# A change to a kernel

A Trainium2 kernel in raw Bass. Each change is traced through the code before it is run; then its result is given, and at the end why.

## The inputs

From the reference program:

~~~python
D_MODEL = 1024
BATCH = 1
SEQ = 1024
DEPTH = 1
MIX_WIDTH = D_MODEL
RWKV_WIDTH = MIX_WIDTH // 2
RWKV_HEAD_DIM = 64
RWKV_HEADS = RWKV_WIDTH // RWKV_HEAD_DIM
RWKV_DECAY_LORA = 64
RWKV_AAA_LORA = 64
RWKV_GATE_LORA = 128
RWKV_GN_EPS = 64e-5
GLA_WIDTH = MIX_WIDTH - RWKV_WIDTH
GLA_HEADS = 4
GLA_DV = GLA_WIDTH // GLA_HEADS
GLA_DK = GLA_DV // 2
GLA_KEY_WIDTH = GLA_HEADS * GLA_DK
GLA_GATE_LORA = 16
GLA_GATE_TEMP = 16.0
GLA_CHUNK = 64
CONV_WIDTH = 3
PLE_DIM = 256
D_FF = -(-8 * D_MODEL // (3 * 256)) * 256
NORM_EPS = 1e-6
RWKV_SPLITS = (RWKV_WIDTH, 2 * RWKV_WIDTH, 3 * RWKV_WIDTH,
               3 * RWKV_WIDTH + 2 * RWKV_DECAY_LORA,
               3 * RWKV_WIDTH + 2 * RWKV_DECAY_LORA + RWKV_AAA_LORA)
RWKV_IN_WIDTH = RWKV_SPLITS[-1] + RWKV_GATE_LORA
GLA_SPLITS = (2 * GLA_KEY_WIDTH + GLA_WIDTH, 2 * GLA_KEY_WIDTH + 2 * GLA_WIDTH)
GLA_IN_WIDTH = GLA_SPLITS[-1] + 2 * GLA_GATE_LORA
IN_WIDTH = RWKV_IN_WIDTH + GLA_IN_WIDTH
GRID_W = 64
def setup_inputs(seed=0):
    out = dict(first_inputs(seed))
    for name, value in second_inputs(seed + 1).items():
        if name != "x":
            out[name + "_2"] = value
    return out
def setup_inputs(seed=0):
    import zlib
    import numpy as np
    out = dict(_drawn_inputs(seed))
    spreads = {}
    factors = {'rwkv_ln_b': 5.857,
     'gla_a_up': 3.0,
     'ple_gate_b': 8.0,
     'ctx_2': 6.264,
     'c_ctx_2': 3.003,
     'b_ada_2': 3.407,
     'norm1_g_2': 8.0,
     'norm2_g_2': 22.074,
     'dw_bias_2': 36.919,
     'conv_ln_g_2': 51.803,
     'conv_ln_b_2': 47.371,
     'rpb_2': 25.1,
     'final_g_2': 21.769}
    for name, (base, spread) in spreads.items():
        noise = np.random.default_rng([zlib.crc32(name.encode()), seed]).standard_normal(out[name].shape)
        drawn = base * np.exp(spread * noise) if base else spread * noise
        out[name] = __import__('jax').numpy.asarray(drawn.astype(out[name].dtype))
    for name, factor in factors.items():
        out[name] = (out[name] * factor).astype(out[name].dtype)
    return out
~~~

## The kernel

This version passes the check below. Parts that the changes do not touch are left out, as marked.

~~~python
import math
from contextlib import ExitStack
import numpy as np
import concourse.bass as bass
from concourse import mybir
F32 = mybir.dt.float32
F32R = mybir.dt.float32r
ALU = mybir.AluOpType
ACTF = mybir.ActivationFunctionType
AX = mybir.AxisListType
PART = 128
TOK = 1024
# ... lines 13 to 21 left out
NSUB = 16
# ... lines 23 to 37 left out
def constants():
# ... lines 39 to 66 left out
    c["gram_mask"] = np.tile(m.reshape(CH, -1), (2, 1))
# ... lines 68 to 76 left out
    c["eye16"] = np.tile(np.eye(16, dtype=f).reshape(1, 1, 256), (32, 2, 1)).reshape(32, 512)
# ... lines 78 to 99 left out
    def one(self, *name):
        self.n += 1
        if name:
            self.at[name] = self.n
        return self.sem, self.step
# ... lines 105 to 113 left out
class Engine(Count):
    def __init__(self, nc, name, eng):
        super().__init__(nc, name, 1)
        self.queue, self.e, self.seen = eng, Mute(), {}
    def wait_ge(self, *marks):
        for counter, n in marks:
            if counter.real and n > self.seen.get(counter, 0):
                self.seen[counter] = n
                self.e.wait_ge(counter.sem, n * counter.step)
# ... lines 123 to 132 left out
def rep(ap, n):
    return ap.unsqueeze(1).to_broadcast([ap.shape[0], n] + list(ap.shape[1:]))
def rep_mid(ap, n):
    return ap.unsqueeze(2).to_broadcast([ap.shape[0], ap.shape[1], n, ap.shape[2]])
def rep_last(ap, n):
    return ap.to_broadcast([ap.shape[0], ap.shape[1], n])
H01 = [slice(0, 64), slice(64, 128)]
class Columns:
    def __init__(self):
        self.rows, self.at, self.n = [], {}, 0
    def add(self, name, ap2d):
        self.at[name] = self.n
        r = 0
        while r < ap2d.shape[0]:
            k = min(ap2d.shape[0] - r, PART - self.n % PART)
            self.rows.append((self.n, k, ap2d[r:r + k, :]))
            self.n += k
            r += k
class Kernel:
    def __init__(self, nc, ins, out):
        self.nc, self.i, self.out = nc, ins, out
        self.counters = []
        self.pe = self.engine("pe", nc.tensor)
        self.act = self.engine("act", nc.scalar)
        self.dve = self.engine("dve", nc.vector)
        self.pool = self.engine("pool", nc.gpsimd)
        self.sp = self.engine("sp", nc.sync)
        self.engines = (self.pe, self.act, self.dve, self.pool, self.sp)
        self.t_misc, self.t_h, self.t_st, self.t_in = (self.transfer(n) for n in ("t_misc", "t_h", "t_st", "t_in"))
        self.t_n, self.t_z, self.t_keep = (self.transfer(n) for n in ("t_n", "t_z", "t_keep"))
        self.t_k, self.t_r = ([self.transfer(f"{n}{k}") for k in range(8)] for n in ("t_k", "t_r"))
# ... lines 164 to 169 stand in the diff
        self.t_d = [self.transfer(f"t_d{n}") for n in range(2)]
        self.t_out = [self.transfer(f"t_out{n}") for n in range(2)]
        self.ps = nc.alloc_psum_tensor("ps", [PART, 8, HALF], F32)
        self.room, self.made, self.also = 0, 0, {}
        self.dram = {}
        for n, shape in (("h", (NBLK, PART, D)), ("rows", (4, D)), ("la", (NBLK, PART, 512)), ("sg", (2, NBLK + 1, PART, RW)), ("lo", (3, PART, TOK)),
                         ("nd", (2, LANES, PART, CH)), ("zd", (2, 8, 4, 2, 2, 16, 16)), ("v", (PART, 4, TOK)), ("y_gla", (PART, 4, TOK)),
                         ("rpb", (HEADS, RPB_R, GRID, PART))):
            self.dram[n] = nc.dram_tensor(f"{n}_dram", shape, F32, kind="Internal").ap()
    def engine(self, name, queue):
        e = Engine(self.nc, name, queue)
        self.counters.append(e)
        return e
    def transfer(self, name):
        t = Count(self.nc, name, 16)
        self.counters.append(t)
        return t
    def sb(self, name, shape, dt=F32):
        n = 4
        for s in shape[1:]:
            n *= s
        self.made += 1
        t = self.nc.alloc_sbuf_tensor_at(f"{name}_{self.made}", shape, dt, offset=self.base + self.room)
        self.room += -(-n // 32) * 32
        assert self.base + self.room <= self.nc.sbuf_usable_end, (name, self.room)
        return t
    def meet(self, me, name, *more):
        me.at["end", name] = me.n
# ... lines 198 to 221 left out
        i, sb = self.i, self.sb
# ... lines 223 to 250 left out
    def plan_block1(self):
        sb = self.sb
# ... lines 253 to 293 left out
        self.g_lal = [sb("g_lal", [PART, 2, 256], F32R) for k in range(2)]
        self.room = r6
        self.gsum_raw = sb("gsum_raw", [PART, 2 * GSLOT * CH])
        self.room = r2 + 4 * 4 * TOK
        self.g_E = [sb("g_E", [PART, 4, GSLOT, CH]) for k in range(2)]
        self.room = r3 + 75 * TOK + TOK // 2
        self.g_o = sb("g_o", [PART, 4, TOK])
        self.room = r3 + 17 * TOK * 4 + 256
        self.rp = sb("b_rp", [HEADS * RPB_R, PART])
        self.room = r3 + 64 * TOK - 4 * TOK
        self.g_tmp = sb("g_tmp", [PART, 2, TOK])
        self.room = r2
        self.rkv = sb("r_rkv", [PART, 12, TOK])
        r4 = self.room
        put = self.put
        self.rw = [[put(112 + 4 * k, "rwr", [PART, D]) for k in range(3)], [put(124 + 4 * k, "rwh", [PART, D], F32R) for k in range(2)],
                   [put(112 + 4 * k, "rwl", [PART, D], F32R) for k in range(3)]]
        self.r_zp = [put(132 + 4.03125 * k, "r_zp", [PART, TOK + 2]) for k in range(2)]
        self.r_sh = [put(140.0625, "r_sh", [PART, TOK]), put(196, "r_sh", [PART, TOK])]
        self.r_alo, self.r_aup = put(144.0625, "r_alo", [CH, TOK]), put(148.0625, "r_aup", [CH, RW])
        self.r_hsel, self.r_omka, self.eye = put(151, "r_hsel", [PART, 2]), put(151.0625, "r_omka", [PART, 4]), put(150.5, "eye", [PART, CH])
        self.bb, self.kk = put(152, "r_bb", [PART, 4, TOK]), put(168, "r_kk", [PART, 4, TOK])
        self.r_wlo, self.r_sglo, self.r_inv = put(152, "r_wlo", [PART, TOK]), put(160, "r_sglo", [PART, TOK]), put(164, "r_inv", [PART, TOK])
        self.r_w0, self.r_sg, self.r_wup = put(96, "r_w0", [PART, 2, RW]), [put(100 + 4 * k, "r_sg", [PART, 2, RW]) for k in range(2)], put(108, "r_wup", [PART, RW])
        self.r_kw = [put(100 + 4 * k, "r_wide", [PART, TOK]) for k in range(2)]
        self.r_t = [put(at, "r_t", [PART, TOK]) for at in (96, 108, 96, 196)]
        self.mod_rows = put(148.0625, "mod_rows", [DC, 4 * PART])
        self.VT = put(96, "s_VT", [PART, NSUB, 4, CH])
        self.room = self.r0 + 112 * 1024
# ... lines 323 to 329 stand in the diff
        self.room = self.r0 + 150 * 1024 + 800
        self.F, self.last = [sb("s_F", [PART, LANES, 1]) for k in range(3)], sb("s_last", [PART, LANES, 1])
        self.room = self.r0 + 32 * 1024
        self.AR, self.MM = ([sb(n, [PART, LANES, 2, CH]) for k in range(3)] for n in ("s_AR", "s_MM"))
        self.ZZ = [sb("s_ZZ", [PART, 4, 2, 2, CH]) for k in range(2)]
        self.room = self.r0 + 184 * 1024
        self.BKT, self.ZZ2, self.Z16 = [sb("s_BKT", [PART, LANES, 2, CH]) for k in range(3)], sb("s_ZZ2", [PART, LANES, 2, CH]), sb("s_Z16", [32, 2, 2, 16, 16])
        self.room = self.r0 + 16 * 1024
        self.NM, self.BK = [sb("s_NM", [PART, LANES, 2, CH]) for k in range(3)], sb("s_BK", [PART, LANES, 2, CH])
        self.r_sglo2, self.r_gup, self.r_hones = put(116, "r_sglo", [PART, TOK]), put(120, "r_gup", [PART, RW]), put(122, "r_hones", [PART, PART])
        self.r_hsel2, self.r_v = put(122.5, "r_hsel", [PART, 2]), put(168, "r_v", [PART, 4, TOK])
        self.r_sq, self.r_wide = [put(at, "r_sq", [PART, TOK]) for at in (124, 128)], [put(at, "r_wide", [PART, TOK]) for at in (112, 136)]
    def split_ring(self, name):
        return [[self.sb(name + part, [PART, D], F32 if part == "r" else F32R) for k in range(2)] for part in "rhl"]
    def put(self, kb, name, shape, dt=F32):
        self.room = self.r0 + int(1024 * kb)
        return self.sb(name, shape, dt)
    def plan_tail(self):
        put, wide, rows = self.put, [PART, DC, TOK], [PART, NBLK, D]
        hf, row = [PART, DC, HALF], [PART, D]
        self.o_w, self.o_wh, self.ys = put(32, "o_w", [PART, DC, D]), put(140, "o_wh", [PART, DC, D], F32R), put(172, "ys_h", wide, F32R)
        self.o_wl, self.ys_l = put(32, "o_wl", [PART, DC, D], F32R), put(0, "ys_l", wide, F32R)
        self.H = put(64, "H", rows)
        self.hn = [(put(96, "hn_h0", hf, F32R), put(112, "hn_l0", hf, F32R)), (put(32, "hn_h1", hf, F32R), put(48, "hn_l1", hf, F32R))]
        self.n_post, self.hs, self.n_pre = put(128, "n_post", row), put(132, "hs", row), put(136, "n_pre", row)
        self.hs4 = [put(188 + 4 * t, "hs4", row) for t in range(4)]
        self.fsum, self.act_g, self.act_h = put(0, "fsum", rows), put(128, "act_g", [PART, TOK]), put(132, "act_h", [PART, TOK])
        self.f1 = self.mlp_tiles(2, uw=156, uh=140, ul=156, dw=172, dl=172, dh=180, hh=188, hl=196)
# ... lines 358 to 473 left out
        sp, w = self.sp, blocks[j]
# ... lines 475 to 480 left out
        sp, w = self.sp, blocks[j]
# ... lines 482 to 503 left out
    def split_low(self, eng, tag, ring, blocks, j):
        n = blocks[j].shape[0] // PART * blocks[j].shape[1]
        eng.wait_ge(self.act[tag, "wh", j])
        if j >= 2:
            eng.wait_ge(self.pe[tag, j - 2])
        eng.e.tensor_tensor(ring[2][j % 2][:, 0:n], ring[0][j % 2][:, 0:n], ring[1][j % 2][:, 0:n].bitcast(F32), ALU.subtract) \
            .then_inc(*eng.one(tag, "wl", j))
# ... lines 511 to 571 left out
    def setup_sp(self):
        sp = self.sp
        sp.e.dma_start(self.ident[:], self.i["k_ident"]).then_inc(*self.t_misc.one("ident"))
        sp.wait_ge(self.dve["zeroed"])
        for at, k, src in self.columns.rows:
            sp.e.dma_start(self.rows[at % PART:at % PART + k, at // PART, 0:src.shape[1]], src).then_inc(*self.t_misc.one("rows"))
        self.meet(sp, "setup")
    def setup_pe(self):
        pe = self.pe
        pe.wait_ge(self.t_misc["rows"])
# ... lines 582 to 632 left out
    def gla_in_sp(self):
        sp, i, blocks = self.sp, self.i, self.gla_blocks()
# ... lines 635 to 641 left out
        for d in range(2):
            sp.e.dma_start(self.g_aup[16 * d:16 * d + 16, 256 * d:256 * d + 256], i["gla_a_up"][0, d]).then_inc(*self.t_misc.one())
            sp.e.dma_start(self.g_ab[:, 256 * d:256 * d + 256], i["gla_a_b"][0, d:d + 1, :].to_broadcast([PART, 256])) \
                .then_inc(*self.t_misc.one("g_ab"))
# ... lines 646 to 652 left out
        sp.e.dma_start(self.dram["rpb"].rearrange("h r q c -> (h r) q c"), rep(self.rp[:], GRID)).then_inc(*self.t_h.one("rpb"))
# ... lines 654 to 656 left out
        sp.e.dma_start(self.dram["la"].rearrange("n p c -> p n c"), self.g_la[:]).then_inc(*self.t_misc.one("la"))
        self.meet(sp, "gla_in", self.t_misc["la"], self.t_h["rpb"])
    def gla_in_pe(self):
        pe, blocks = self.pe, self.gla_blocks()
        def decays(t):
            pe.wait_ge(self.dve["alo"], self.t_misc["g_ab"], self.act["x_inv"])
# ... lines 663 to 666 left out
        after = {(j, 1): (lambda t=j - 2: decays(t)) for j in range(2, 6)}
        after[0, 1] = lambda: self.over_pe("x", NBLK, self.x_w[0][:].rearrange("p a b -> p (a b)"))
# ... lines 669 to 674 left out
    def gla_in_act(self):
# ... lines 676 to 685 left out
        act.e.activation(two(self.g_inv[:]), self.ps[:, 6:8, :], ACTF.Copy).then_inc(*act.one("x_inv"))
        act.wait_ge(act["cc"])
        hs = (slice(0, NBLK // 2), slice(NBLK // 2, NBLK))
        for j in range(13):
# ... lines 690 to 698 left out
            if j == 4:
                act.c.activation(self.g_qkv[:, 0:2, :], self.g_qkv[:, 0:2, :], ACTF.Copy, scale=CH ** -0.5).then_inc(*act.one())
# ... lines 701 to 711 left out
    def gla_in_dve(self):
# ... lines 713 to 726 left out
        for j in range(13):
# ... lines 728 to 734 left out
            to = self.g_alo[:] if j == 0 else z[:, 1:TOK + 1] if j < 9 else o[:]
            dve.c.tensor_tensor(two(to), self.bank2(j, rows), two(self.g_inv[0:rows]), ALU.mult).then_inc(*dve.one("g_read", j))
# ... lines 737 to 746 left out
            for t in (2 * j - 4, 2 * j - 3) if 2 <= j < 6 else ():
                dve.wait_ge(self.pe["g_la", t], self.t_misc["g_ab"])
# ... lines 749 to 761 left out
    def gla_scan_sp(self):
        sp, i, la = self.sp, self.i, self.dram["la"]
        sp.e.dma_start(self.g_eye[:], i["k_stack_eye"]).then_inc(*self.t_misc.one())
        sp.e.dma_start(self.gsum_raw[:], i["k_gsum"]).then_inc(*self.t_misc.one())
        sp.e.dma_start(self.gmask[:].rearrange("p a c -> p (a c)"), i["k_gla_mask"]).then_inc(*self.t_misc.one("gmask"))
# ... lines 767 to 797 left out
    def gla_scan_pe(self):
# ... lines 799 to 807 left out
        pe.wait_ge(act["gsum"], act["g_VT", 3], dve["g_VT", 7], self.t_misc["gmask"])
# ... lines 809 to 862 left out
    def gla_scan_act(self):
        pe, act, dve, ps = self.pe, self.act, self.dve, self.ps
        L = [slice(0, 2), slice(2, 4)]
        self.gla_high_act(0)
        act.wait_ge(self.t_misc["gmask"])
        self.part_act(self.gsum[:].rearrange("p a c -> p (a c)"), self.gsum_raw[:], "gsum")
        for b in range(4):
            act.wait_ge(pe["g_VT", b])
            act.e.activation(self.g_VT[:, 2 * b:2 * b + 2].rearrange("p c l v -> p (c l v)"), ps[:, b, :], ACTF.Copy).then_inc(*act.one("g_VT", b))
# ... lines 872 to 879 left out
        def keys(n, d):
            act.wait_ge(pe["g_sc", n, d])
            act.e.activation(self.g_KeT[n % 2][:, L[d]], ps[:, 2 + 2 * d:4 + 2 * d, 448:512], ACTF.Copy).then_inc(*act.one("g_KeT", n, d))
        for u in range(-2, NSUB):
            n, g = u + 1, u + 2
            if 0 <= u < NSUB - 1:
                act.wait_ge(dve["g_S", u - 1])
                for l in range(4):
                    last = (CH - 1, 0)[l // 2]
                    act.e.activation(self.g_S[(u + 1) % 2][:, l, :], self.g_S[u % 2][:, l, :], ACTF.Copy,
# ... lines 890 to 896 left out
            if 0 <= u < NBLK:
                act.wait_ge(pe["g_oo", u])
                for d in range(2):
                    act.e.activation(self.gla_out_of(u, d), self.gla_made(d), ACTF.Copy).then_inc(*act.one("g_o", u))
# ... lines 901 to 909 left out
    def gla_scan_dve(self):
        pe, act, dve, ps = self.pe, self.act, self.dve, self.ps
        L = [slice(0, 2), slice(2, 4)]
# ... lines 913 to 916 left out
        dve.wait_ge(act["gsum"], self.t_misc["gmask"])
        def scores(n, d):
            SM, P = self.g_SM[d], self.g_P[n % 2][:, L[d]]
            last = (CH - 1, 0)[d]
            dve.wait_ge(act["g_KeT", n, d])
            dve.c.tensor_tensor(SM[:], ps[:, 2 + 2 * d:4 + 2 * d, 0:GLEV * CH + 1], rep(self.gmask[:, d], 2), ALU.mult).then_inc(*dve.one("g_sm", n, d))
# ... lines 923 to 927 left out
        for u in range(-2, NSUB):
# ... lines 929 to 933 left out
            for d in range(2) if g < NSUB else ():
                W, E = self.gla_tokens(g, d), self.g_E[g % 2][:, L[d]]
                dve.wait_ge(act["g_E", g, 1, d])
                dve.e.tensor_tensor(self.g_Kb[g % 2][:, L[d]], rep_mid(self.g_qkv[:, 2:4, W], GLEV + 1), E[:, :, 0:GLEV + 1], ALU.mult).then_inc(*dve.one())
                if u >= 0:
                    dve.wait_ge(pe["g_oo", u])
                dve.e.tensor_tensor(self.g_Qs[g % 2][:, L[d]], rep_mid(self.g_qkv[:, 0:2, W], GLEV + 1), E[:, :, 1:GSLOT], ALU.mult).then_inc(*dve.one("g_Qs", g, d))
            if 0 <= u < NSUB - 1:
                S = self.g_S[(u + 1) % 2][:].rearrange("p (d l) v -> p d (l v)", d=2)
# ... lines 943 to 996 left out
    def rwkv_in_sp(self):
        sp, i, blocks, sg = self.sp, self.i, self.rwkv_blocks(), self.dram["sg"]
# ... lines 999 to 1002 left out
        for dst, src in ((self.r_hsel[:], i["k_head_sel"]), (self.r_aup[:], i["rwkv_a_up"][0]), (self.eye[:], i["k_stack_eye"])):
            sp.e.dma_start(dst, src).then_inc(*self.t_misc.one())
        for d in range(2):
            sp.e.dma_start(self.r_wup[CH * d:CH * d + CH, :], i["rwkv_w_up"][0, d]).then_inc(*self.t_misc.one())
            sp.e.dma_start(self.r_w0[:, d, :], i["rwkv_w0"][0, d:d + 1, :].to_broadcast([PART, RW])).then_inc(*self.t_misc.one("r_small"))
# ... lines 1008 to 1026 left out
        for t, n in ((self.tri[:].rearrange("p a b -> p (a b)"), i["k_tri"]), (self.gram_mask[:].rearrange("p a b c -> p (a b c)"), i["k_gram_mask"]),
                     (self.lev_mask[:].rearrange("p a b c -> p (a b c)"), i["k_lev_mask"][:, 4 * 2 * CH:])):
            sp.e.dma_start(t, n).then_inc(*self.t_misc.one())
# ... lines 1030 to 1032 left out
        sp.e.dma_start(self.eye16[:].rearrange("p d b c -> p (d b c)"), i["k_eye16"]).then_inc(*self.t_misc.one("r_const"))
# ... lines 1034 to 1037 left out
    def rwkv_job_pe(self, kind, n):
        pe, act, dve, ps = self.pe, self.act, self.dve, self.ps
        if kind == "sg":
            pe.wait_ge(self.t_misc["r_small"], act["r_wlo"], dve["sg", n - 1] if n else act["xr_inv"])
# ... lines 1042 to 1066 left out
    def rwkv_in_pe(self):
        blocks, after = self.rwkv_blocks(), {}
# ... lines 1069 to 1080 left out
        self.pe.wait_ge(self.t_misc["r_const"], self.act["av", 3])
# ... lines 1082 to 1088 left out
    def rwkv_job_act(self, kind, n):
# ... lines 1090 to 1105 left out
        elif kind == "VT":
# ... lines 1107 to 1109 left out
            act.e.activation(self.VT[:, :, n, :], self.ps[:, 6:8, :].rearrange("p b (t c) -> p (b t) c", c=CH), ACTF.Copy).then_inc(*act.one("VT", n))
    def rwkv_in_act(self):
        act, dve, blocks = self.act, self.dve, self.rwkv_blocks()
        act.wait_ge(self.pe["xr", "over"])
        act.e.activation(two(self.r_inv[:]), self.ps[:, 6:8, :], ACTF.Copy).then_inc(*act.one("xr_inv"))
# ... lines 1115 to 1190 left out
            dve.c.tensor_tensor(s[0:rows], z[0:rows, 0:TOK], z[0:rows, 2:TOK + 2], ALU.add).then_inc(*dve.one())
            dve.c.scalar_tensor_tensor(out=s[0:rows], in0=s[0:rows], scalar=0.5, in1=z[0:rows, 1:TOK + 1], op0=ALU.mult, op1=ALU.subtract) \
                .then_inc(*dve.one())
            if j >= 11:
                dve.wait_ge(self.pe["VT", j - 11], self.t_k[j - 11]["v", j - 11])
            dve.c.scalar_tensor_tensor(out=dst, in0=s[0:rows], scalar=mu, in1=z[0:rows, 1:TOK + 1], op0=ALU.mult, op1=ALU.add) \
                .then_inc(*dve.one("r_sh", j))
            if j in (4, 6, 7, 9, 11, 12, 14):
                self.ada_bias_dve(4 + (4, 6, 7, 9, 11, 12, 14).index(j))
            if (j + 1, 0) in self.RJOBS:
                self.rwkv_job_dve(*self.RJOBS[j + 1, 0])
            if j == 10:
                self.scaled_keys_dve(2)
            if 11 <= j < 14:
                self.scaled_kk_dve(j - 11)
        self.scaled_keys_dve(3)
        self.scaled_kk_dve(3)
        self.ada_bias_dve(11)
        self.ada_gain_dve()
        dve.wait_ge(self.pe["mod_rows"])
        dve.e.tensor_copy(self.mod_rows[:], self.ps[0:DC, 5, :]).then_inc(*dve.one("mod_rows"))
        self.meet(dve, "rwkv_in")
    def rwkv_zero_pool(self):
        pool = self.pool
        pool.wait_ge(self.pe["r", 14])
        for x in (self.ZZ[0][:], self.ZZ[1][:], self.B[:, 0:4, :]):
            pool.e.memset(x, 0.0).then_inc(*pool.one())
    def blocks_there(self, eng, counter, n, ks):
# ... lines 1219 to 1225 stand in the diff
        if n >= 2:
            eng.wait_ge(self.pe["l4", n - 2, 1], self.dve["zz", n - 2, 1])
        for k in ks:
            eng.e.dma_start(self.ZZ[n % 2][16 * k:16 * k + 16, :, :, :, 16 * (k % 4):16 * (k % 4) + 16].rearrange("i x d w c -> i (x d w) c"),
                            zd[n % 2, k].rearrange("x d w i c -> i (x d w) c")).then_inc(*counter.one("in", n))
    def rwkv_scan_sp(self):
        sp, sg, pe, dve = self.sp, self.dram["sg"], self.pe, self.dve
        nd, zd = self.dram["nd"], self.dram["zd"]
# ... lines 1234 to 1255 stand in the diff
                         (self.r_sglo2[:], self.dram["lo"][2])):
            sp.e.dma_start(dst, src).then_inc(*self.t_misc.one("ro"))
        sp.e.dma_start(self.r_v[:], self.dram["v"]).then_inc(*self.t_keep.one("v_back"))
        self.meet(sp, "rwkv_scan", self.t_misc["ro"], self.t_keep["v_back"])
    def hb(self, d, b, at=0):
        return self.ps[:, 4 * d + b, at:at + 256].rearrange("p (l t) -> p l t", t=CH)
    def fb(self, d, b):
        return self.ps[:, 4 * d + b, :].rearrange("p (l t) -> p l t", t=PART)
    def heads_pe(self, d, b, wide, at, terms, *name):
        pe = self.pe
        for x in range(4):
            for H in H01:
                for n, (lhsT, rhs) in enumerate(terms):
                    r, at_x = rhs(4 * d + x, H), x * wide + at
                    mm = pe.e.matmul(self.ps[H, 4 * d + b, at_x:at_x + r.shape[-1]], lhsT(4 * d + x, H), r, start=(n == 0), stop=(n == len(terms) - 1))
        mm.then_inc(*pe.one(*name))
    def cum_pe(self, t):
        pe = self.pe
        pe.wait_ge(self.t_in["sig", t])
        for d in range(2):
            for x in range(4):
                mm = pe.e.matmul(self.ps[:, 4 * d + 3, blk(x)], self.sig[:, d, blk(x)], self.tri[:, d, :], start=True, stop=True)
            mm.then_inc(*pe.one("cum", t, d))
    def right_sides_pe(self, u):
        pe, act, dve = self.pe, self.act, self.dve
        tok = [w[0] // CH for w in self.gla_where(u // 2, u % 2)]
        S, AR, MM = self.S[u % 2], self.AR[u % 3], self.MM[u % 3]
        for d in range(2):
            pe.wait_ge(dve["scaled", u, d], self.pool["zero"])
            if u:
                pe.wait_ge(act["U", u - 1, d], self.yes(u - 1)["y", u - 1, d])
            self.heads_pe(d, 2, CH, 0, ((lambda l, H: MM[H, l, 0, :], lambda l, H: self.VT[H, tok[l // 4], l % 4, :]),
# ... lines 1288 to 1290 left out
    def rwkv_scan_pe(self):
        pe, act, dve, ps = self.pe, self.act, self.dve, self.ps
        for u in range(-2, NSUB):
            n, m = u + 2, u + 1
            sums = u % 2 == 0 and (u + 4) // 2 < NBLK
            if u >= 0:
                tok = [w[0] // CH for w in self.gla_where(u // 2, u % 2)]
                S, XT, AR, BKT, MM, NM = self.S[u % 2], self.XT[u % 2], self.AR[u % 3], self.BKT[u % 3], self.MM[u % 3], self.NM[u % 3]
                v = lambda l, H: self.VT[H, tok[l // 4], l % 4, :]
            if n < NSUB:
                AR_n = self.AR[n % 3]
                for w, name in ((0, "gb"), (1, "gk")):
# ... lines 1303 to 1313 left out
            if u == NSUB - 1:
                pe.wait_ge(self.t_misc["ro"])
# ... lines 1316 to 1327 left out
            if u >= 0:
                for d in range(2):
                    self.heads_pe(d, 2, CH, 0, ((lambda l, H: S[H, l, :], lambda l, H: AR[H, l, 1, :]), (v, lambda l, H: MM[H, l, 1, :]),
                                                (lambda l, H: self.U[H, l, :], lambda l, H: NM[H, l, 1, :])), "yy", u, d)
            if n < NSUB:
                for d in range(2):
                    pe.wait_ge(dve["nm", n, d])
# ... lines 1335 to 1345 left out
            if 0 <= m < NSUB:
                NM_m, ZZ, ZZ2 = self.NM[m % 3], self.ZZ[m % 2], self.ZZ2
                pe.wait_ge(self.t_z["in", m], self.t_zb["in", m])
# ... lines 1349 to 1371 left out
    def exps_act(self, t):
        act, pe, dve, ps = self.act, self.pe, self.dve, self.ps
        L = [slice(0, 4), slice(4, 8)]
        for d in range(2):
            cum = ps[:, 4 * d + 3, :].rearrange("p (l s t) -> p l s t", l=4, s=2)
            inc, edge, end = (slice(1, CH + 1), slice(0, CH))[d], (slice(0, 1), slice(CH, CH + 1))[d], (slice(CH - 1, CH), slice(0, 1))[d]
            act.wait_ge(pe["cum", t, d])
            if t:
                act.wait_ge(dve["pr", 2 * t - 1])
            act.e.activation(self.Eb[:, L[d], :, inc], cum, ACTF.Exp).then_inc(*act.one())
            act.e.activation(self.Eb[:, L[d], :, edge], cum[:, :, :, end], ACTF.Exp, scale=-1.0).then_inc(*act.one())
            act.e.activation(self.En[:, L[d]], cum, ACTF.Exp, scale=-1.0).then_inc(*act.one("Ei", t, d))
    def rwkv_scan_act(self):
        pe, act, dve, ps = self.pe, self.act, self.dve, self.ps
        L = [slice(0, 4), slice(4, 8)]
        for u in range(-2, NSUB):
            if u >= 0:
                for d in range(2):
                    act.wait_ge(pe["rh", u, d])
                    act.e.activation(self.Rn[:, L[d]], self.hb(d, 2), ACTF.Copy, scale=-1.0).then_inc(*act.one("Rn", u, d))
                for d in range(2):
                    act.wait_ge(pe["uu", u, d])
                    act.e.activation(self.U[:, L[d]], self.hb(d, 2, 256), ACTF.Copy).then_inc(*act.one("U", u, d))
            if 0 <= u < NSUB // 2:
                for d in range(2):
                    tok = self.gla_where(u // 2, u % 2)[d][0]
                    act.wait_ge(pe["yy", u, d])
                    act.e.activation(self.B[:, 0:4, tok:tok + CH], self.hb(d, 2), ACTF.Copy).then_inc(*act.one("y", u, d))
            if u + 2 < NSUB:
                for d in range(2):
# ... lines 1402 to 1407 stand in the diff
    def rwkv_scan_pool(self):
# ... lines 1409 to 1429 stand in the diff
            p, q, k = 15 - s, s, 15 - s
            zn, nn = 512, 256
            part = self.tmp16[:, 0:2 * k * (s + 1)].rearrange("p (d i c) -> p d i c", d=2, i=k)
            rows = both(Z, zn + (q + 1) * 16, p, [[16, k], [1, s + 1]])
            pivot = both(Z, zn + q * 16, p * 16 + p, [[0, k], [1, s + 1]])
            col = both(N, nn + (q + 1) * 16 + q, p, [[16, k], [0, s + 1]])
            dve.c.tensor_tensor(part, col, pivot, ALU.mult).then_inc(*dve.one())
            dve.c.tensor_tensor(rows, rows, part, ALU.subtract).then_inc(*dve.one())
        if end == 15:
            dve.c.tensor_copy(self.Z16[:, :, 0], self.Z16[:, :, 1].rearrange("p d i c -> p d c i")).then_inc(*dve.one("x16", n))
    def rwkv_scan_dve(self):
        pe, act, dve, ps = self.pe, self.act, self.dve, self.ps
        L = [slice(0, 4), slice(4, 8)]
        rkv = self.rkv
        dve.e.memset(self.last[:], 1.0).then_inc(*dve.one())
        dve.wait_ge(self.t_misc["r_const"])
        for d in range(2):
            dve.at["scaled", 0, d] = dve.n
        def both(x, y):
            return bass.AP(tensor=x.tensor, offset=x.offset, ap=[x.ap[0], [y.offset - x.offset, 2]] + list(x.ap[1:]))
        def products(n):
            t, AR, BK, F = n // 2, self.AR[n % 3], self.BK, self.F[n % 3]
            (tok, s), (tok_b, s_b) = self.gla_where(t, n % 2)
            W, W_b = slice(tok, tok + CH), slice(tok_b, tok_b + CH)
            def decays(at, at_b):
                return both(self.Eb[:, L[0], s, at:at + CH], self.Eb[:, L[1], s_b, at_b:at_b + CH])
            def lanes(x):
                return x.rearrange("p (d x) t -> p d x t", d=2)
            Ei, Ex, En = decays(1, 0), decays(0, 1), both(self.En[:, L[0], s], self.En[:, L[1], s_b])
            end = both(self.Eb[:, L[0], s, CH:CH + 1], self.Eb[:, L[1], s_b, 0:1])
            dve.wait_ge(act["Ei", t, 0], act["Ei", t, 1])
            if n >= 3:
                dve.wait_ge(pe["yy", n - 3, 1])
            if n:
                dve.wait_ge(pe["tr", n - 1, 1])
            dve.c.tensor_tensor(lanes(F[:]), lanes(self.last[:]), end, ALU.mult).then_inc(*dve.one())
            dve.e.tensor_tensor(lanes(AR[:, :, 0]), both(self.kk[:, :, W], self.kk[:, :, W_b]), Ex, ALU.mult).then_inc(*dve.one())
            dve.e.tensor_tensor(lanes(BK[:, :, 0]), both(self.bb[:, :, W], self.bb[:, :, W_b]), En, ALU.mult).then_inc(*dve.one())
# ... lines 1468 to 1474 stand in the diff
                S, Sn = self.S[u % 2], self.S[(u + 1) % 2]
                for d in range(2):
# ... lines 1477 to 1487 stand in the diff
                    dve.e.tensor_tensor(Sn[:, L[d]], Sn[:, L[d]], rep_last(self.F[m % 3][:, L[d]], CH), ALU.mult).then_inc(*dve.one("scaled", m, d))
            if u >= NSUB // 2:
                for d in range(2):
                    tok = self.gla_where(u // 2, u % 2)[d][0]
                    yv = self.B[:, 0:4, tok:tok + CH]
                    dve.wait_ge(pe["yy", u, d], act["y", NSUB - 1 - u, 1 - d])
                    dve.e.tensor_tensor(yv, yv, self.hb(d, 2), ALU.add).then_inc(*dve.one("y", u, d))
            if u == NSUB - 2:
                for c in range(4):
                    self.rwkv_rk_dve(c)
            if u + 3 < NSUB:
                products(u + 3)
            if 0 <= m < NSUB:
                for d in range(2):
                    dve.wait_ge(pe["p4", m, d])
                    dve.e.tensor_tensor(self.T[:, L[d]], self.hb(d, 0), rep(self.lev_mask[:, 0, d], 4), ALU.mult).then_inc(*dve.one("t4", m, d))
            if 0 <= m < NSUB:
                for d in range(2):
                    dve.wait_ge(pe["l4", m, d])
                    dve.e.tensor_tensor(self.ZZ2[:, L[d]], self.ZZ[m % 2][:, :, d],
                                        self.fb(d, 1).rearrange("p l (w c) -> p l w c", w=2), ALU.subtract).then_inc(*dve.one("zz", m, d))
# ... lines 1509 to 1522 stand in the diff
        sp.e.dma_start(self.B[:, 4:8, :], self.dram["y_gla"]).then_inc(*self.t_in.one("y_gla_back"))
        self.chunks_sp("o", self.o_w, "w_out")
        sp.wait_ge(self.pe["ro_sums", 3])
        self.row_sp(self.n_post, self.i["norm_mix_post"], self.t_b[0], "n_post")
        sp.wait_ge(self.pe["ro_bonus", 3])
        for t in range(NBLK):
            sp.e.dma_start(self.H[:, t, :], self.i["x"].rearrange("b (n p) c -> n p (b c)", p=PART)[t]).then_inc(*self.t_r[t].one("x", t))
        self.meet(sp, "rwkv_out", self.t_in["y_gla_back"])
    def chunks_sp(self, tag, dst, name, *free):
        self.sp.wait_ge(*free)
        for k in range(DC):
            self.sp.e.dma_start(dst[:, k, :], self.i[name][0][blk(k), :]).then_inc(*self.t_k[k].one(tag, k))
    def chunk_high_act(self, tag, high, x, k):
        self.act.wait_ge(self.t_k[k][tag, k])
        self.part_act(high[:, k, :], x[:, k, :], tag, "wh", k)
    def low_in_place(self, eng, low, x, high, *name):
        eng.e.tensor_tensor(low, x, high.bitcast(F32), ALU.subtract).then_inc(*eng.one(*name))
    def head_sum_pe(self, src, base, *name):
        pe = self.pe
        for h in range(2):
            mm = pe.e.matmul(self.ps[:, base + h, :], self.r_hones[:], src[:, half(h)], start=True, stop=True)
        mm.then_inc(*pe.one(*name))
    def rwkv_bonus_pe(self, c, base):
        self.pe.wait_ge(self.dve["ro_rk", c])
        self.head_sum_pe(self.rkv[:, c, :], base, "ro_bonus", c)
    def rwkv_out_pe(self):
        pe, dve, act = self.pe, self.dve, self.act
        def mean(c, base):
# ... lines 1551 to 1596 left out
    def rwkv_out_act(self):
# ... lines 1598 to 1606 left out
        def wide(c):
# ... lines 1608 to 1610 left out
            act.e.activation(self.r_wide[c % 2][:].rearrange("p (b h w) -> p b h w", b=NBLK, h=2),
                             self.st[:, 1, 16 * c:16 * c + 16].rearrange("p (b h) -> p b h", h=2).unsqueeze(3).to_broadcast([PART, NBLK, 2, CH]),
                             ACTF.Copy).then_inc(*act.one("ro_wide", c))
# ... lines 1614 to 1715 left out
        act.e.activation(junk, x, ACTF.Square, accum_out=self.st[:, 0, c]).then_inc(*act.one(tag, "sq", t))
# ... lines 1717 to 1754 left out
        sp, i = self.sp, self.i
# ... lines 1756 to 1822 left out
        sp, pe = self.sp, self.pe
# ... lines 1824 to 1843 left out
    def part_act(self, high, x, *name):
        self.act.e.activation(high, x, ACTF.Copy).then_inc(*self.act.one(*name))
    def part_dve(self, low, x, high, *name):
        self.dve.e.tensor_tensor(low, x, high.bitcast(F32), ALU.subtract).then_inc(*self.dve.one(*name))
    def mlp_pe(self, tag, f, nblk, nb, x, read, turn, ready, between=lambda: None):
        pe, act, dve, ps = self.pe, self.act, self.dve, self.ps
        def ups(g, order):
# ... lines 1851 to 1853 left out
            for b, h in order:
                pair = b if nb == 2 else s
                back = g - 1 if nb == 2 else g - 2
                if h == 0:
                    pe.wait_ge(read(back, b) if back >= 0 else dve[{"f": "n1", "m": "n7"}[tag], "h", NBLK - 2 + pair])
# ... lines 1859 to 2003 left out
    def ple_sp(self):
        sp, i, pe = self.sp, self.i, self.pe
        sp.wait_ge(pe["f", "up", self.LAST, 1])
        sp.e.dma_start(self.p_row[:], i["p"].rearrange("a b (n p) c -> p (a b n) c", p=PART)).then_inc(*self.t_in.one("p"))
        sp.e.dma_start(self.pj[:], i["ple_proj"][0].rearrange("(c p) n -> p c n", p=PART)).then_inc(*self.t_misc.one("pj"))
# ... lines 2009 to 2070 left out
    def ple_act(self):
        act, pe, dve = self.act, self.pe, self.dve
        act.wait_ge(self.t_misc["pj"], dve["f", "hl", self.LAST])
# ... lines 2074 to 2084 left out
        for t in range(NBLK):
            act.wait_ge(pe["pp", t])
            act.e.activation(two(self.e[:, t, :]), self.bank2(t), ACTF.Copy).then_inc(*act.one("e", t))
        self.h2_high_act(0)
        self.h2_high_act(1)
        for t in range(NBLK + 1):
            if t == NBLK - 1:
                act.wait_ge(dve["gb", t])
                self.split_high_act("u", self.cw, self.in2_blocks(), 0)
            if t < NBLK:
                act.wait_ge(dve["gb", t])
# ... lines 2096 to 2120 left out
    def ple_dve(self):
# ... lines 2122 to 2141 left out
        for t in range(NBLK + 1):
# ... lines 2143 to 2147 left out
            if t < NBLK:
                dve.wait_ge(pe["gate", t])
                dve.c.tensor_tensor(self.bank2(t), self.bank2(t), two(self.b_row[:]), ALU.add).then_inc(*dve.one("gb", t))
# ... lines 2151 to 2169 left out
    def ada_act(self, q):
        act, g, k = self.act, q // DC, q % DC
        act.wait_ge(self.t_a[q % 4]["aw", q])
        for who in self.ada_whos(q):
# ... lines 2174 to 2177 left out
            to = self.a_t[who] if k else (self.a_x, self.a_c)[who][g % 2]
            act.e.activation(to[:], self.aw[q % 4][:], ACTF.Copy, scale=self.cc[:, k, who:who + 1]).then_inc(*act.one("ada", q, who))
# ... lines 2180 to 2215 left out
    def mixers2_sp(self):
        sp, i, pe, act, dve = self.sp, self.i, self.pe, self.act, self.dve
        blocks = self.in2_blocks()
        sp.e.dma_start(self.crow[:], i["ctx_2"].rearrange("a (n p) c -> p (a n) c", p=PART)).then_inc(*self.t_in.one("ctx"))
        sp.e.dma_start(self.swap[:], i["k_swap"]).then_inc(*self.t_misc.one("swap"))
        for j in range(2, 20):
            self.split_load_sp("u", self.cw, blocks, j, self.pool if j == 2 else self.dve)
            if j == 15:
                sp.wait_ge(pe["VV", 3])
                sp.e.dma_start(self.rope[0][:], i["k_rope_cos"]).then_inc(*self.t_misc.one())
                sp.e.dma_start(self.rope[1][:], i["k_rope_sin"]).then_inc(*self.t_misc.one("rope"))
        sp.wait_ge(dve["ln_sum"])
        sp.e.dma_start(self.cmask[:], i["k_col_mask"]).then_inc(*self.t_misc.one())
        sp.e.dma_start(self.aeye[:], i["k_stack_eye"]).then_inc(*self.t_misc.one("a_const"))
# ... lines 2230 to 2266 left out
    def swap_pe(self, c, src, base, *ready):
        pe = self.pe
        pe.wait_ge(self.t_misc["swap"], *ready)
# ... lines 2270 to 2295 left out
        after = {(j, 0): (lambda j=j: self.context_product_pe(j)) for j in range(8, 16)}
        after[0, 0] = lambda: self.hx_turn_pe(NBLK - 2)
        after[1, 0] = lambda: self.hx_turn_pe(NBLK - 1)
        after[1, 1] = self.context_pe
        for n in range(4):
            after[9 + n, 1] = lambda n=n: self.values_turn_pe(n)
        after[13, 1] = lambda: self.swap_pe(4, self.kr[:, 0, :], 6, act["u", 12], act["VV", 3])
        after[15, 1] = lambda: self.swap_pe(5, self.kr[:, 1, :], 6, act["u", 13], dve["rope", 4])
# ... lines 2304 to 2317 left out
    def mixers2_act(self):
# ... lines 2319 to 2326 left out
        for j in range(20):
# ... lines 2328 to 2338 left out
            elif j < 12:
# ... lines 2340 to 2342 left out
                act.e.activation(two(self.vT[n % 2][:]), self.bank2(j), ACTF.Copy).then_inc(*act.one("u", j))
                if n:
                    act.wait_ge(pe["VV", n - 1])
                act.e.activation(self.vcT[:], self.ps[:, 4, 0:CTX], ACTF.Copy).then_inc(*act.one("kvc", j))
                act.at["vT", n] = act.n
                self.values_out_act(n - 1)
            else:
                dst = self.q[:, j - 16, :] if j >= 16 else self.kr[:, j - 12, :]
                act.e.activation(two(dst), self.bank2(j), ACTF.Copy, scale=self.SC if j >= 16 else 1.0).then_inc(*act.one("u", j))
                if j < 16:
                    act.e.activation(self.kc[:, j - 12, :], self.ps[:, 4, 0:CTX], ACTF.Copy).then_inc(*act.one("kvc", j))
# ... lines 2354 to 2376 left out
    def values_out_act(self, n):
# ... lines 2378 to 2381 left out
        act.e.activation(self.VVe[:, :, blk(n)], self.turned(6), ACTF.Copy).then_inc(*act.one())
        act.e.activation(self.vc[:, :, blk(n)], self.ps[:, 5, 0:CTX].rearrange("p (a c) -> p a c", a=2), ACTF.Copy).then_inc(*act.one("VV", n))
    def mixers2_dve(self):
# ... lines 2385 to 2411 left out
        def rope(c, base):
            src, dst = (self.q[:, c, :], self.qr[:, c, :]) if c < 4 else (self.kr[:, c - 4, :], self.kr[:, c - 4, :])
            dve.wait_ge(pe["rope", c], self.t_misc["rope"])
# ... lines 2415 to 2482 left out
        sp = self.sp
        self.meet(sp, "attention")
    def attention_pe(self):
# ... lines 2486 to 2527 left out
        pe.wait_ge(self.t_misc["a_const"])
# ... lines 2529 to 2544 left out
    def attention_act(self):
# ... lines 2546 to 2557 left out
        def turned(g, n):
# ... lines 2559 to 2561 left out
            act.e.activation(self.PT[:, 2 * n * HALF:(2 * n + 1) * HALF], ps[:, 4 + 2 * n, :], ACTF.Copy).then_inc(*act.one("PT", g, n))
        def folded(t):
            act.wait_ge(pe["fold", t])
            for n in range(2):
                tok = (2 * t + n) * GRID
                act.e.activation(self.Ya[:, :, tok:tok + GRID], ps[:, 7, :].rearrange("p (u n c) -> p n u c", u=4, n=2)[:, n], ACTF.Copy).then_inc(*act.one("Y", t))
# ... lines 2568 to 2579 left out
    def attention_dve(self):
        pe, act, dve, ps = self.pe, self.act, self.dve, self.ps
        dve.wait_ge(self.t_misc["a_const"])
        def softmax(g):
            t, pr = divmod(g, 4)
            nctx, high, s_win, s_ctx = self.a_st[t % 2]
            if t == 0:
                dve.e.tensor_tensor(self.bias[:, pr], self.bias[:, pr], rep(self.cmask[:], RPB_R), ALU.add).then_inc(*dve.one("bias"))
# ... lines 2588 to 2623 left out
        sp, i = self.sp, self.i
# ... lines 2625 to 2658 left out
    def y2_high_act(self, t):
        act = self.act
        act.e.activation(self.y2_h[:, 0:4, blk(t)], self.Ya[:, :, blk(t)], ACTF.Copy).then_inc(*act.one())
        act.e.activation(self.y2_h[:, 4:8, blk(t)], self.Yc[:, :, blk(t)], ACTF.Copy).then_inc(*act.one("y2_h", t))
# ... lines 2663 to 2772 left out
        sp, out = self.sp, self.out.rearrange("b (n p) c -> n p (b c)", p=PART)
# ... lines 2774 to 2795 left out
~~~

## The check

Each version is built for the chip and then run in the instruction-level simulator with its race detector on. The run must end, and the outputs must be finite and agree with the reference within bounds. A version can fail by a data race, a semaphore race, a deadlock, NaN or inf, wrong values, a read of memory that it has not written, or a refusal by the build. The simulator fills memory that was never written with NaN and refuses most reads of bytes that still belong to an earlier tile.

## Change 1, to the kernel above

~~~diff
--- before.py
+++ after.py
@@ -164,6 +164,7 @@
         self.t_b = [self.transfer(f"t_b{k}") for k in range(4)]
         self.t_lat = [self.transfer(f"t_lat{k}") for k in range(2)]
         self.t_zb, self.t_nb = self.transfer("t_zb"), self.transfer("t_nb")
+        self.t_no = self.transfer("t_no")
         self.t_x = [self.transfer(f"t_x{k}") for k in range(3)]
         self.t_a = [self.transfer(f"t_a{k}") for k in range(4)]
         self.t_w = [self.transfer(f"t_w{n}") for n in range(2)]
@@ -323,7 +324,7 @@
         self.tri, self.gram_mask, self.lev_mask = sb("tri", [PART, 2, PART]), sb("gram_mask", [PART, 2, 2, CH]), sb("lev_mask", [PART, 2, 2, CH])
         self.sig = sb("sig", [PART, 2, RW])
         self.En, self.Eb = sb("s_En", [PART, LANES, 2, CH]), sb("s_Eb", [PART, LANES, 2, CH + 1])
-        self.eye16, self.N16 = sb("eye16", [32, 2, 16, 16]), sb("s_N16", [32, 2, 16, 16])
+        self.eye16, self.N16 = sb("eye16", [32, 2, 16, 16]), [sb("s_N16", [32, 2, 16, 16]) for k in range(2)]
         self.XT, self.S = ([sb(n, [PART, LANES, CH]) for k in range(2)] for n in ("s_XT", "s_S"))
         self.T, self.Rn, self.U = (sb(n, [PART, LANES, CH]) for n in ("s_T", "s_Rn", "s_U"))
         self.tmp16 = put(150, "s_tmp16", [32, 128])
@@ -1219,7 +1220,7 @@
         nd = self.dram["nd"]
         for k in ks:
             for d in range(2):
-                eng.e.dma_start(self.N16[4 * k:4 * k + 4, d], nd[n % 2, 4 * d:4 * d + 4, 16 * k:16 * k + 16, 16 * (k % 4):16 * (k % 4) + 16]) \
+                eng.e.dma_start(self.N16[n % 2][4 * k:4 * k + 4, d], nd[n % 2, 4 * d:4 * d + 4, 16 * k:16 * k + 16, 16 * (k % 4):16 * (k % 4) + 16]) \
                     .then_inc(*counter.one("in", n))
     def inverse_back(self, eng, counter, n, ks):
         zd = self.dram["zd"]
@@ -1234,22 +1235,23 @@
         def sig(t):
             sp.wait_ge(pe["cum", t - 1, 1])
             sp.e.dma_start(self.sig[:], sg[:, t].rearrange("d p c -> p d c")).then_inc(*self.t_in.one("sig", t))
+        def back(n):
+            sp.wait_ge(dve["x16", n])
+            sp.e.dma_start(zd[n % 2].rearrange("k x d w i c -> (k x) (d w i c)"), self.Z16[:].rearrange("p d w i c -> p (d w i c)")) \
+                .then_inc(*self.t_z.one("out", n))
+            sp.wait_ge(self.t_z["out", n], self.pool["zero"])
+            self.inverse_back(sp, self.t_z, n, range(0, 8, 2))
         sig(1)
         for n in range(NSUB):
             sp.wait_ge(dve["nm", n, 1])
-            sp.e.dma_start(nd[n % 2].rearrange("l p c -> p l c"), self.NM[n % 3][:, :, 0, :]).then_inc(*self.t_n.one("out", n))
+            sp.e.dma_start(nd[n % 2].rearrange("l p c -> p l c"), self.NM[n % 3][:, :, 0, :]).then_inc(*self.t_no.one("out", n))
+            sp.wait_ge(self.t_no["out", n])
+            self.blocks_there(sp, self.t_n, n, range(0, 5))
             if n:
-                sp.wait_ge(self.t_z["out", n - 1], self.pool["zero"])
-                self.inverse_back(sp, self.t_z, n - 1, range(0, 8, 2))
-            sp.wait_ge(self.t_n["out", n])
-            self.blocks_there(sp, self.t_n, n, range(0, 5))
+                back(n - 1)
             if n % 2 and (n + 3) // 2 < NBLK:
                 sig((n + 3) // 2)
-            sp.wait_ge(dve["x16", n])
-            sp.e.dma_start(zd[n % 2].rearrange("k x d w i c -> (k x) (d w i c)"), self.Z16[:].rearrange("p d w i c -> p (d w i c)")) \
-                .then_inc(*self.t_z.one("out", n))
-        sp.wait_ge(self.t_z["out", NSUB - 1])
-        self.inverse_back(sp, self.t_z, NSUB - 1, range(0, 8, 2))
+        back(NSUB - 1)
         i = self.i
         sp.wait_ge(dve["pr", NSUB - 1])
         for dst, src in ((self.r_hones[:], i["k_head_ones"]), (self.r_hsel2[:], i["k_head_sel"]), (self.r_gup[:], i["rwkv_g_up"][0]),
@@ -1402,6 +1404,8 @@
                     act.wait_ge(pe["tr", u + 2, d])
                     act.e.activation(self.BKT[(u + 2) % 3][:, L[d]].rearrange("p l w c -> p l (w c)"), self.fb(d, 0), ACTF.Copy) \
                         .then_inc(*act.one("BKT", u + 2, d))
+                act.wait_ge(self.t_z["out", u + 1] if u + 1 >= 0 else self.t_misc["r_const"])
+                act.e.activation(self.Z16[:, :, 1], self.eye16[:], ACTF.Copy).then_inc(*act.one("one", u + 2))
             if u % 2 == 0 and (u + 4) // 2 < NBLK:
                 self.exps_act((u + 4) // 2)
         self.meet(act, "rwkv_scan")
@@ -1409,21 +1413,19 @@
         pool = self.pool
         pool.e.memset(self.S[0][:], 0.0).then_inc(*pool.one("zero"))
         for n in range(NSUB + 1):
+            if n < NSUB:
+                pool.wait_ge(self.t_no["out", n])
+                self.blocks_there(pool, self.t_nb, n, range(5, 8))
             if n:
                 pool.wait_ge(self.t_z["out", n - 1], pool["zero"])
                 self.inverse_back(pool, self.t_zb, n - 1, range(1, 8, 2))
-            if n < NSUB:
-                pool.wait_ge(self.t_misc["r_const"])
-                pool.e.tensor_copy(self.Z16[:, :, 1], self.eye16[:]).then_inc(*pool.one("one", n))
-                pool.wait_ge(self.t_n["out", n])
-                self.blocks_there(pool, self.t_nb, n, range(5, 8))
         self.meet(self.pool, "rwkv_scan")
     def substitute_dve(self, n, first, end):
         dve = self.dve
         if first == 0:
-            dve.wait_ge(self.pool["one", n])
+            dve.wait_ge(self.act["one", n])
             dve.wait_ge(self.t_n["in", n], self.t_nb["in", n])
-        N, Z = self.N16[:, 0], self.Z16[:, 0, 1]
+        N, Z = self.N16[n % 2][:, 0], self.Z16[:, 0, 1]
         def both(x, second, first, rest):
             return bass.AP(tensor=x.tensor, offset=x.offset + first, ap=[x.ap[0], [second - first, 2]] + rest)
         for s in range(first, end):
@@ -1468,7 +1470,14 @@
             dve.e.tensor_tensor(lanes(AR[:, :, 1]), both(rkv[:, 0:4, W], rkv[:, 0:4, W_b]), Ei, ALU.mult).then_inc(*dve.one())
             dve.e.tensor_tensor(lanes(BK[:, :, 1]), both(rkv[:, 4:8, W], rkv[:, 4:8, W_b]), En, ALU.mult).then_inc(*dve.one())
             dve.c.tensor_copy(lanes(self.last[:]), end).then_inc(*dve.one("pr", n))
+        def masked(w, n):
+            to, name = ((self.NM[n % 3], "nm"), (self.MM[n % 3], "mm"))[w]
+            for d in range(2):
+                dve.wait_ge(pe[("gb", "gk")[w], n, d])
+                dve.e.tensor_tensor(to[:, L[d]].rearrange("p l a b -> p l (a b)"), self.fb(d, w),
+                                    rep(self.gram_mask[:, d].rearrange("p a b -> p (a b)"), 4), ALU.mult).then_inc(*dve.one(name, n, d))
         products(0)
+        masked(0, 0)
         for u in range(-2, NSUB):
             n, m = u + 2, u + 1
             if 0 <= u < NSUB - 1:
@@ -1477,11 +1486,7 @@
                     dve.wait_ge(pe["ss", u, d])
                     dve.e.tensor_tensor(Sn[:, L[d]], S[:, L[d]], self.hb(d, 3), ALU.add).then_inc(*dve.one("S", u, d))
             if n < NSUB:
-                for w, to, name in ((0, self.NM[n % 3], "nm"), (1, self.MM[n % 3], "mm")):
-                    for d in range(2):
-                        dve.wait_ge(pe[("gb", "gk")[w], n, d])
-                        dve.e.tensor_tensor(to[:, L[d]].rearrange("p l a b -> p l (a b)"), self.fb(d, w),
-                                            rep(self.gram_mask[:, d].rearrange("p a b -> p (a b)"), 4), ALU.mult).then_inc(*dve.one(name, n, d))
+                masked(1, n)
             if u >= 0 and m < NSUB:
                 dve.wait_ge(dve["S", u, 1])
                 for d in range(2):
@@ -1509,14 +1514,14 @@
                 for d in range(2):
                     dve.wait_ge(pe["p5", m, d])
                     dve.e.tensor_tensor(self.T[:, L[d]], self.hb(d, 0), rep(self.lev_mask[:, 1, d], 4), ALU.mult).then_inc(*dve.one("t5", m, d))
-            if n < NSUB:
-                self.substitute_dve(n, 0, 4)
             if 0 <= m < NSUB:
                 for d in range(2):
                     dve.wait_ge(pe["l5", m, d])
                     dve.e.tensor_tensor(self.XT[m % 2][:, L[d]], self.ZZ2[:, L[d], 1], self.hb(d, 1), ALU.subtract).then_inc(*dve.one("xt", m, d))
+            if n + 1 < NSUB:
+                masked(0, n + 1)
             if n < NSUB:
-                self.substitute_dve(n, 4, 15)
+                self.substitute_dve(n, 0, 15)
         self.meet(dve, "rwkv_scan")
     def rwkv_out_sp(self):
         sp = self.sp
~~~

### Trace

1. Hunks in order.
 - New counter `t_no`, step 16.
 - `N16` becomes a list of two [32,2,16,16] tiles; `XT, S, T, Rn, U` shift by 2048 bytes.
 - `blocks_there` writes `N16[n % 2]`.
 - SP: the `nd` store counts on `t_no`; `blocks_there(n)` precedes the new `back(n-1)`.
 - ACT: takes over the copy of `eye16` into `Z16[:, :, 1]`, marked `one`.
 - Pool: loses that copy and its `r_const` wait; `blocks_there(n)` moves before `inverse_back(n-1)`.
 - `substitute_dve` waits `act["one", n]` and reads `N16[n % 2]`.
 - DVE: `masked(0, 0)` before the loop, `masked(1, n)` in it, `masked(0, n + 1)` after `xt`, and one `substitute_dve(n, 0, 15)` at the end.

2. Space. From 112 KiB: three masks 3072, `sig` 4096, `En` 4096, `Eb` 4160, `eye16` 2048, `N16` 4096, `XT` and `S` 8192, `T/Rn/U` 6144, total 35904 bytes, ending at 147.06 KiB. `mod_rows` starts at 148.06 and `tmp16` at 150. The late loads at 116 to 122.5 KiB meet only tiles ahead of `N16`. `S[0]` now lies at 137.06 to 139.06, inside the old `r_zp[1]`; before, it lay across both `r_zp` tiles. The phase gate's lines are left out. The sum fits.

3. Does the early mask deadlock? At DVE u=-2: `products(0)` and `masked(0,0)` are done; `masked(1,0)`, `products(1)`, then `masked(0,1)` waits `pe["gb",1]`, which PE issues at its u=-1. PE at u=-2 needs `nm 0`, already made. Middle trip u=4: `products(7)` comes before `masked(0,7)` on DVE, and PE's `gb 7` opens its u=5. SP `back(5)` needs `x16 5` from DVE u=3, and PE's `l4` for m=5 needs it at u=4. Last: u=13 has n+1=16 and skips the mask; `back(15)` after the loop serves m=15 at u=14. PE's waits before `gb` are left out; the printed lines show no cycle.

4. Does `masked(0, n+1)` overwrite a live `NM`? At u it writes `NM[(u+3) % 3]`, the slot of u. `products(u+3)` in the same trip already ran `dve.wait_ge(pe["yy", n - 3, 1])`, that is `yy` of u, the last printed reader. The `nd` store of u finished before `blocks_there(u)`, whose loads `substitute_dve(u)` awaited two trips earlier. The slot is free.

5. `Z16` on ACT. For n=0 ACT waits `r_const`; for n=6 (u=4) it waits `t_z["out", 5]`. That count is 5*5+1=26; SP issues `in 5` only after its own wait for 26, so no later increment can meet it early. The store of `Z16` is then read out and DVE's `x16 5` lies behind it. DVE waits `one` before touching `Z16` again, which also covers `Z16[:, :, 0]`. The operands are fp32 SBUF on partitions 0 to 31, legal for ACT. The wait needs `x16` of the previous trip, so exps later on ACT's queue are not blocked in a ring. Sound.

6. Buffers of the block loads. `blocks_there(n+1)` writes `N16[(n+1) % 2]`, last read by `substitute_dve(n-1)`; that precedes `masked(0, n+1)` on DVE, and SP waits `nm n+1`. `nd[n % 2]` is rewritten by out n+2, after `nm n+2`, which follows `substitute_dve(n)` and its wait for the loads of n. Bytes are protected by the two slots.

7. `t_no`: SP waits each store before issuing the next, so Pool's `pool.wait_ge(self.t_no["out", n])` can only be first met by store n. Pool dropping `r_const` loses nothing it reads.

8. Are the block loads' own counters safe? `t_n` now holds only `in`: 5 ks times 2 d = 10 DMAs per n, so `t_n["in", n]` is 10(n+1), a semaphore wait for 160(n+1). The waiter is in `substitute_dve(n)`: `dve.wait_ge(self.t_n["in", n], self.t_nb["in", n])`. In the earlier code `nm n+1` came after that wait, so the loads of n+1 could not be issued until the loads of n were known to have landed. Now `masked(0, n + 1)` stands ahead of `substitute_dve(n, 0, 15)`.

9. Trip n=0, numbers: SP issues ten DMAs on `t_n` (target 160). `back` is skipped. SP then waits only `nm 1`, which DVE gives before its wait for 160; SP stores `nd[1]`, waits `t_no["out",1]`, and issues ten more DMAs on `t_n`. Nothing printed makes SP wait for 160. DVE's wait can therefore be open with twenty DMAs in flight on one semaphore. Middle trip n=6: between the two batches SP waits `x16 5`, `t_z["out",5]`, `l4 3`, `nm 7`, `t_no["out",7]`; `x16 5` proves only that batch 5 landed. Last pair, n=14 and 15, is the same.

10. Does queue order close it? Each DMA has an outer size of 4, so it runs on few engines. The Trainium skill's DMA page says completion is not FIFO per issuing engine, that HWDGE posts the unused increments at once, and that two DMAs in flight sharing one semaphore let a later one fill an earlier one's count. So batch n+1 may supply part of the 160(n+1). Order on SP's queue is no wait.

11. `t_nb` on Pool has the same shape: six DMAs per n, batch n+1 issued after `t_no["out", n+1]` and `t_z["out", n-1]`, neither of which proves batch n. By contrast `t_z` stays clean: out n+1 follows `x16 n+1`, which follows `xt n`, behind PE's wait for `t_z["in", n]`.

12. Weighing. Arithmetic is unchanged, slots and space hold, and no cycle shows. What is left is the shared count: `N16` got two slots, but `t_n` and `t_nb` still have one semaphore each while two batches may be open, from n=0 on. In simulated time the older batch will likely land first, so values may come out right; a detector that asks for ordering between wait and increments should object. The forecast is a semaphore race at DVE's wait for `t_n`/`t_nb`. The remaining doubt is whether same-queue DMAs are counted as ordered there.

Verdict before the run: it fails with a semaphore race (chance of passing: 33 in 100).

### Result

The version failed with a semaphore race.

~~~text
SemaphoreRace: SP (I-579) increments semaphore 109:t_n from 160 to 176 and is not ordered after DVE (I-25010)'s wait for it >= 160, which can be met by SP (I-566) (incremented it to 16), SP (I-567) (incremented it to 32), SP (I-568) (incremented it to 48), SP (I-569) (incremented it to 64), SP (I-570) (incremented it to 80), SP (I-571) (incremented it to 96), SP (I-572) (incremented it to 112), SP (I-573) (incremented it to 128), SP (I-574) (incremented it to 144), SP (I-575) (incremented it to 160) and also by SP (I-567) (incremented it to 32), SP (I-568) (incremented it to 48), SP (I-569) (incremented it to 64), SP (I-570) (incremented it to 80), SP (I-571) (incremented it to 96), SP (I-572) (incremented it to 112), SP (I-573) (incremented it to 128), SP (I-574) (incremented it to 144), SP (I-575) (incremented it to 160) and this update: on hardware the wait may pass after either.
~~~

## Trying a fix

Steps 8 to 11 found this fault: SP (I-579) raises `t_n` from 160 to 176 for a second batch while DVE (I-25010) may still wait for 160. `t_nb` has the same shape. Alternate batches need separate counters on both queues, which keeps the early mask.

~~~diff
--- before.py
+++ after.py
@@ -166,4 +166,6 @@
         self.t_zb, self.t_nb = self.transfer("t_zb"), self.transfer("t_nb")
         self.t_no = self.transfer("t_no")
+        self.t_blk = [self.t_n, self.transfer("t_n1")]
+        self.t_blkb = [self.t_nb, self.transfer("t_nb1")]
         self.t_x = [self.transfer(f"t_x{k}") for k in range(3)]
         self.t_a = [self.transfer(f"t_a{k}") for k in range(4)]
@@ -1247,5 +1249,5 @@
             sp.e.dma_start(nd[n % 2].rearrange("l p c -> p l c"), self.NM[n % 3][:, :, 0, :]).then_inc(*self.t_no.one("out", n))
             sp.wait_ge(self.t_no["out", n])
-            self.blocks_there(sp, self.t_n, n, range(0, 5))
+            self.blocks_there(sp, self.t_blk[n % 2], n, range(0, 5))
             if n:
                 back(n - 1)
@@ -1416,5 +1418,5 @@
             if n < NSUB:
                 pool.wait_ge(self.t_no["out", n])
-                self.blocks_there(pool, self.t_nb, n, range(5, 8))
+                self.blocks_there(pool, self.t_blkb[n % 2], n, range(5, 8))
             if n:
                 pool.wait_ge(self.t_z["out", n - 1], pool["zero"])
@@ -1425,5 +1427,5 @@
         if first == 0:
             dve.wait_ge(self.act["one", n])
-            dve.wait_ge(self.t_n["in", n], self.t_nb["in", n])
+            dve.wait_ge(self.t_blk[n % 2]["in", n], self.t_blkb[n % 2]["in", n])
         N, Z = self.N16[n % 2][:, 0], self.Z16[:, 0, 1]
         def both(x, second, first, rest):
~~~

Batch n+2 reuses the counter of batch n only after `nm n+2`, which DVE makes after `substitute_dve(n)` and its wait. Pool gets the same order through `t_no["out", n+2]`. Batch n+1 counts elsewhere. Two more semaphores are needed, and no SBUF. The remaining risk is a fault the first message hid, most likely in the left-out waits of PE around the earlier mask; the printed order of `t_z`, `t_zb` and `t_no` holds, so a pass is likelier. Chance of passing: 84 in 100.

The patched version passed the check.

The run confirms that alternating counters on both queues satisfy the check; it did not test the `t_nb` half alone, and the patched version was not run on a chip. The patch cures the fault: batch n+2 reuses a counter only after DVE has waited for batch n. It gives up two semaphores and no part of the change: batch n+1 may still be issued while DVE's wait for batch n is open.

## Why change 1 failed

The message shows, and the Trainium skill's DMA page states, that DMAs in flight on one semaphore can fill each other's count. The next batch's increments must therefore be ordered after the wait or after the increments that it counted. In the earlier kernel `nm` of n+1 came a trip after `substitute_dve(n)` had waited for the loads of n. On a chip DVE could read stale `N16`, so harm is possible; not run.

The trace in hindsight. The forecast was right. Steps 8 to 10 decided it: `nm` of n+1 is given ahead of DVE's wait, and SP waits for nothing that orders the next batch's increments on `t_n` after that wait or after the increments that it counts.

Step 6's order of the marks holds, since `masked(0, n + 2)` runs a trip after `substitute_dve(n)`; but its protection of `nd[n % 2]` and of `N16[n % 2]` rests on the wait for the loads of n, which the shared count lets pass early.

Step 12's doubt, whether DMAs of one queue count as ordered, is settled for their increments on one semaphore: both batches are SP's and the checker objects. The `t_nb` fault of step 11 is not in the message; the patched version gives that counter an alternate too. Step 2 leaned on a phase gate left out and step 3 on PE waits left out; the patched version kept both arrangements and passed.

To carry over. When a change moves a producer's mark ahead of the consumer's wait on a DMA semaphore, check whether the next batch's increments on that semaphore are still ordered after the wait or after the increments that it counts; a second data slot does not separate the counts.
